# A change to a kernel

A Trainium2 kernel in raw Bass. Each change is traced through the code before it is run; then its result is given, and at the end why.

## The inputs

From the reference program:

~~~python
D_MODEL = 1024
BATCH = 1
SEQ = 256
DEPTH = 1
DEC_BATCH = 1
DEC_SEQ = 1024
PAST_LEN = 128
D_MIX = D_MODEL
CONV_W = D_MIX // 2
CONV_K = 3
N_HEADS = 4
V_DIM = (D_MIX // 2) // N_HEADS
QK_DIM = V_DIM // 2
QK_W = N_HEADS * QK_DIM
V_W = N_HEADS * V_DIM
N_GATES = 4
CHUNK = 128
N_EXPERTS = 16
EXPERT_FF = 1024
CAPACITY_FACTOR = 2
EPS = 1e-6
SPLITS = (CONV_W, 2 * CONV_W, 3 * CONV_W,
          3 * CONV_W + QK_W, 3 * CONV_W + 2 * QK_W,
          3 * CONV_W + 2 * QK_W + V_W, 3 * CONV_W + 2 * QK_W + 2 * V_W)
D_IN = 3 * CONV_W + 2 * QK_W + 2 * V_W + N_GATES * N_HEADS
kernel_name = "hybrid_conv_mlstm_ec_moe_encoder"
_drawn_inputs = setup_inputs
def setup_inputs(seed: int = 0) -> dict:
    key = jax.random.key(seed)
    ks = jax.random.split(key, 16)
    f32 = jnp.float32
    x_prompt = jax.random.normal(ks[0], (BATCH, SEQ, D_MODEL), f32)
    x_sample = jax.random.normal(ks[1], (DEC_BATCH, DEC_SEQ, D_MODEL), f32)
    norm1_g = 1.0 + 0.05 * jax.random.normal(ks[2], (DEPTH, D_MODEL), f32)
    w_in = jax.random.normal(ks[3], (DEPTH, D_MODEL, D_IN), f32) * D_MODEL ** -0.5
    conv_w = jax.random.normal(ks[4], (DEPTH, CONV_K, CONV_W), f32) * CONV_K ** -0.5
    i_bias = 0.1 * jax.random.normal(ks[5], (DEPTH, 2, N_HEADS), f32)
    f_bias = jnp.linspace(3.0, 6.0, N_HEADS, dtype=f32)[None, None, :] + \
        0.1 * jax.random.normal(ks[6], (DEPTH, 2, N_HEADS), f32)
    gate_bias = jnp.stack([i_bias[:, 0], f_bias[:, 0], i_bias[:, 1], f_bias[:, 1]], axis=1)
    head_norm_g = 1.0 + 0.05 * jax.random.normal(ks[7], (DEPTH, V_W), f32)
    w_out = jax.random.normal(ks[8], (DEPTH, D_MIX, D_MODEL), f32) * D_MIX ** -0.5
    norm2_g = 1.0 + 0.05 * jax.random.normal(ks[9], (DEPTH, D_MODEL), f32)
    w_router = jax.random.normal(ks[10], (DEPTH, D_MODEL, N_EXPERTS), f32) * D_MODEL ** -0.5
    w_gate = jax.random.normal(ks[11], (DEPTH, N_EXPERTS, D_MODEL, EXPERT_FF), f32) * D_MODEL ** -0.5
    w_up = jax.random.normal(ks[12], (DEPTH, N_EXPERTS, D_MODEL, EXPERT_FF), f32) * D_MODEL ** -0.5
    w_down = jax.random.normal(ks[13], (DEPTH, N_EXPERTS, EXPERT_FF, D_MODEL), f32) * EXPERT_FF ** -0.5
    final_g = 1.0 + 0.05 * jax.random.normal(ks[14], (D_MODEL,), f32)
    return {"x_prompt": x_prompt, "x_sample": x_sample, "norm1_g": norm1_g, "w_in": w_in,
            "conv_w": conv_w, "gate_bias": gate_bias, "head_norm_g": head_norm_g, "w_out": w_out,
            "norm2_g": norm2_g, "w_router": w_router, "w_gate": w_gate, "w_up": w_up,
            "w_down": w_down, "final_g": final_g}
def setup_inputs(seed=0):
    import zlib
    import numpy as np
    out = dict(_drawn_inputs(seed))
    spreads = {}
    factors = {'head_norm_g': 2.889, 'norm2_g': 3.206}
    for name, (base, spread) in spreads.items():
        noise = np.random.default_rng([zlib.crc32(name.encode()), seed]).standard_normal(out[name].shape)
        drawn = base * np.exp(spread * noise) if base else spread * noise
        out[name] = __import__('jax').numpy.asarray(drawn.astype(out[name].dtype))
    for name, factor in factors.items():
        out[name] = (out[name] * factor).astype(out[name].dtype)
    return out
~~~

## The kernel

This version passes the check below. Parts that the changes do not touch are left out, as marked.

~~~python
from contextlib import ExitStack
import concourse.bass as bass
from concourse import mybir
ALU = mybir.AluOpType
ACT = mybir.ActivationFunctionType
AX_X = mybir.AxisListType.X
F32 = mybir.dt.float32
F32R = mybir.dt.float32r
BF16 = mybir.dt.bfloat16
U32 = mybir.dt.uint32
P = 128
NEG = -1.0e30
# ... lines 13 to 22 left out
def hybrid_conv_mlstm_moe(nc, x_prompt, x_sample, norm1_g, w_in, conv_w, gate_bias, head_norm_g, w_out,
                          norm2_g, w_router, w_gate, w_up, w_down, final_g, y_prompt, y_sample):
    D = x_prompt.shape[2]
    SP_, SS_ = x_prompt.shape[1], x_sample.shape[1]
    T = SP_ + SS_
    KD = D // P
# ... lines 29 to 31 left out
    H = gate_bias.shape[2]
# ... lines 33 to 39 left out
    CAPP, CAPS = 2 * SP_ // NE, 2 * SS_ // NE
    NC = CAPP + CAPS
    EPS = 1e-6
    VA = DV + 1
    VPAD = DV + 2
# ... lines 45 to 67 left out
    CH = 256
# ... lines 69 to 101 left out
    CHG = CH + 4 * H
# ... lines 103 to 109 left out
    with out:
        def sem(name):
            return out.enter_context(nc.semaphore(name))
        def keep(name, shape, dt=F32):
            return out.enter_context(nc.sbuf_tensor(name, shape, dt))
        psum = out.enter_context(nc.psum_tensor("psum", [P, 8, 512], F32))
# ... lines 116 to 120 left out
        def stage_buffers(specs, *inner):
            got = {}
            with ExitStack() as s:
                for n, shape, dt in specs:
                    got[n] = s.enter_context(nc.sbuf_tensor(n, shape, dt))
                for part in inner:
                    with ExitStack() as t:
                        for n, shape, dt in part:
                            got[n] = t.enter_context(nc.sbuf_tensor(n, shape, dt))
# ... lines 130 to 158 left out
        LOW, HIGH, EVERY = 0, 1, slice(0, KD)
# ... lines 160 to 182 left out
        scan_small = [("negm", [P, 2, 2 * H, P], F32), ("SD", [P, 2 * H, P], F32), ("hgc", [P, H], F32),
                      ("g2c", [P, KD], F32), ("wr", [P, KD, NE], F32), ("sm", [P, 2, 16], F32),
                      ("ms", [P, 2, 3, H + 1], F32), ("nlm", [P, 2], F32)]
        scan_in = [("kTs", [P, 2, 2, P], F32), ("qz", [P, 2, H, P], F32), ("vs", [P, 2, H, VPAD], F32),
                   ("inter", [P, 2, 4, P], F32), ("sts", [P, 2, 2, 2, VPAD], F32)]
        scan_work = [("E", [P, 2, 2 * H, P], F32), ("qs", [P, 2 * H, P], F32), ("hb", [P, H, DV], F32),
# ... lines 189 to 196 left out
        QUARTERS = SP_ // KD
# ... lines 198 to 212 left out
        SEL = PROMPT + NE
        AFF = keep("AFF", [SEL, SS_ // 2])
        GV = keep("GV", [SEL, P])
        GI = keep("GI", [SEL, P], U32)
# ... lines 217 to 234 left out
            [("spare", [P, KD * 2 * NC], F32)])
        xc = (f["xc0"], f["xc1"])
        spare = f["spare"]
        same_token = spare[:, 2 * D:2 * D + P]
        fs = spare[:, 2 * D + P:2 * D + P + 4 * NT].rearrange("p (a n) -> p a n", a=4)
        fl = spare[:, 2 * D + 2 * P:2 * D + 2 * P + 10].rearrange("p (a n) -> p a n", a=5)
        eps = spare[:, 2 * D + 2 * P + 32:2 * D + 2 * P + 33]
        gains = colS[:, :, :].rearrange("p a c -> p (a c)")
        gf, gfq = gains[:, 0:D], gains[:, D:D + CH]
        FINAL = [0, 1, 8, 9, 2, 3, 4, 5, 6, 7]
        FINAL_BATCHES = [(0, 4), (4, NT)]
        def final_tile(n):
            if n < 8:
                return f["eraw"][:, n // 2, D * (n % 2):D * (n % 2) + D]
            return spare[:, D * (n - 8):D * (n - 8) + D]
        S = {n: sem("s_" + n) for n in (
            "bar act_ch dve_ch pool_ch "
            "x_in0 x_in1 x_in2 x_in3 x_in4 g1_in g1_small const zeroed small_in sumsq rooted xn_done xT_ps hn_hi hn_lo hn_nar "
            "w_in0 w_in1 gT_ps w_hid w_hi w_lo w_nar proj ev_act ev_dve st0 st1 st2 st3 "
            "soft rows_t rows_exp rows_nat rows_out colT_ps "
            "cst_in dcb_in col_done wo_in0 wo_in4 wo_in5 wo_in6 wo_in7 wo_hi wo_lo l1_0 l1_1 kT_ps wk_done u_ps st_upd st_out0 st_out1 "
            "ld0 ld1 ldm0 ldm1 ld_mix0 ld_mix1 ld_x0 ld_x1 padded qs_done s_ps e_exp e_done sd_done num_ps router "
            "den_done hb_done ht_done hsum mix_done mixT_ps mxh_done mxl_done o_ps x1_done "
            "x1_out0 x1_out1 sum2 tk_done tk_out0 tk_out1 xT_ps2 xT_done "
            "lg_part part_done lg_ps lgmax exps aff_done choiceT_ps topk sel_done "
            "er0 er1 er2 er3 er4 er5 er6 er7 ehi elo idx_cp gath gath_p exT_ps xc_hi xc_lo xb_done "
            "gu_ps gu_add sg_done hid_done hc_hi hc_lo hb_bf dn_ps y_done scat settled "
            "conv_done cvl_done aff_out g2b_in tk_scaled gf_in f_in0 f_in1 f_in2 f_in3 f_in4 f_sum f_root f_y f_out f_out_p f_gath f_same f_row f_sq f_quart f_done f_set").split()}
        x_in = (S["x_in0"], S["x_in1"], S["x_in2"], S["x_in3"], S["x_in4"])
        w_ind, stg = (S["w_in0"], S["w_in1"]), (S["st0"], S["st1"], S["st2"], S["st3"])
        l1, ld = (S["l1_0"], S["l1_1"]), (S["ld0"], S["ld1"])
        ldm = (S["ldm0"], S["ldm1"])
        ld_mix, ld_x = (S["ld_mix0"], S["ld_mix1"]), (S["ld_x0"], S["ld_x1"])
        wo_in, st_out = (S["wo_in0"], S["wo_in4"], S["wo_in5"], S["wo_in6"], S["wo_in7"]), (S["st_out0"], S["st_out1"])
        x1_out, tk_out = (S["x1_out0"], S["x1_out1"]), (S["tk_out0"], S["tk_out1"])
        er = (S["er0"], S["er1"], S["er2"], S["er3"], S["er4"], S["er5"], S["er6"], S["er7"])
        f_in = (S["f_in0"], S["f_in1"], S["f_in2"], S["f_in3"], S["f_in4"])
        def barrier(eng, k):
            eng.drain().then_inc(S["bar"], 1)
            eng.wait_ge(S["bar"], 5 * k)
        def arrive(eng):
            eng.drain().then_inc(S["bar"], 1)
        def rows_of(row):
            return row.partition_broadcast(P).rearrange("p a n -> p (a n)")
        seqs = [(0, NTP), (NTP, NT)]
        fwd = list(range(NT))
        bwd = [c for lo, hi in seqs for c in range(hi - 1, lo - 1, -1)]
        starts = [lo for lo, _ in seqs]
        def natural(ap2, lo, hi):
            return ap2[:, lo * P:hi * P]
        def reverse(ap2, lo, hi):
            return ap2[:, hi * P - 1:lo * P - 1:-1] if lo else ap2[:, hi * P - 1::-1]
        ORDER = list(range(NTP, NT)) + list(range(NTP))
        NS = NT - NTP
        def tokens_of(n):
            return slice(ORDER[n] * P, (ORDER[n] + 1) * P)
        NLD = 7
        def logit_bank(m):
            return 5 if m < NS else m - NS + 2
        def joint(m):
            return m >= NS
        LATE = NS - 1
        def by_half(h):
            return 2 * (h % 2) + h // 2
        def colslot(c, q):
            return 3 * c + q
        NB = 12
        TOKEN_BANK, FIRST_BANKS = 7, (7, 6, 5)
        def raw_slot(s, j):
            return (4 * s + j) % RAW
        def raw_loads(s, j):
            return (4 * s + j) // RAW + s
        def gate_up_tiles(t2):
            return t2.rearrange("p (k n) -> p k n", k=KD)
        def token_slots(x, g):
            if g < 2:
                return x[:, 4 * g:4 * g + 4, 0:CAPS]
            return x[:, :, CAPS:NC].rearrange("p (j c) t -> p c j t", c=2)
        def token_psum(bank, g):
            if g < 2:
                return psum[:, bank, :].rearrange("p (k t) -> p k t", k=4)
            return psum[:, bank, 0:CH].rearrange("p (c j t) -> p c j t", c=2, j=4)
        block = out.enter_context(nc.Block())
        @block.sync
        def _(sp):
            def load_tokens(i):
                lo, hi = BATCHES[i]
                for n in range(lo, hi):
                    sp.dma_start(b["xa"][:, n, :], x_chunk[n]).then_inc(x_in[i], 16)
            def load_chunk(j):
                if j >= 2:
                    sp.wait_ge(S["w_lo"], j - 1)
                col = chunks[j][1]
                sp.dma_start(b["wraw"][:, j % 2, :, :], w_in[0, :, col:col + CH]
                             .rearrange("(k p) n -> p k n", p=P)).then_inc(w_ind[j % 2], 16)
            load_tokens(0)
            with nc.allow_non_contiguous_dma(reason="gains and gate columns"):
                sp.dma_start(b["g1c"][:, :], norm1_g[0].rearrange("(k p) -> p k", p=P)).then_inc(S["g1_in"], 16)
                sp.dma_start(b["graw"][:, :, :], w_in[0, :, c_gates:c_gates + 4 * H]
                             .rearrange("(k p) n -> p k n", p=P)).then_inc(S["g1_in"], 16)
            load_chunk(0)
            sp.wait_ge(w_ind[0], 16)
            for i in range(1, len(BATCHES)):
                load_tokens(i)
            load_chunk(1)
            sp.wait_ge(S["zeroed"], 1)
            with nc.allow_non_contiguous_dma(reason="biases and taps"):
                for row, g in ((0, 0), (32, 2), (64, 1), (96, 3)):
                    sp.dma_start(b["gbias"][row:row + H, 0:1], gate_bias[0, g, :]
                                 .rearrange("(h a) -> h a", a=1)).then_inc(S["small_in"], 16)
                for k in range(3):
                    sp.dma_start(b["cw"][:, k, :], conv_w[0, k, :].rearrange("(c p) -> p c", p=P)
                                 ).then_inc(S["small_in"], 16)
            def load_state_step(i):
                if i == 0:
                    sp.wait_ge(S["colT_ps"], 3)
                    sp.wait_ge(S["rows_out"], 16 * 6)
                    with nc.allow_non_contiguous_dma(reason="decays by head"):
                        for half in range(2):
                            for dr in range(2):
                                for pr in range(2):
                                    r = 4 * dr + 2 * pr + half
                                    sp.dma_start(b["dcb"][64 * half:64 * half + 64, dr, pr, :],
                                                 decay_d[r:r + 1, :].partition_broadcast(64)
                                                 .rearrange("p a n -> p (a n)")).then_inc(S["dcb_in"], 16)
                    for q in range(NST):
                        sp.wait_ge(stg[q], 16 * len([g for g in after_v if stage_no[g] % NST == q]))
                if i >= 2:
                    sp.wait_ge(S["u_ps"], i - 1)
                for dr, c in ((0, fwd[i]), (1, bwd[i])):
                    t = slice(c * P, (c + 1) * P)
                    sp.dma_start(b["kT1"][:, i % 2, dr, :, :], qk_d[2:4, :, t].rearrange("r p t -> p r t")
                                 ).then_inc(l1[i % 2], 16)
                    sp.dma_start(b["v1"][:, i % 2, dr, :, 0:DV], v_d[t, :].rearrange("t (h n) -> t h n", h=H)
                                 ).then_inc(l1[i % 2], 16)
            step_after = [5, 5] + [pgroups[g][0] + 2 for g in STATE_AT[:NT - 3]]
            for j in range(NCH + 1):
                for i in range(NT - 1):
                    if step_after[i] == j - 1:
                        load_state_step(i)
                if 2 <= j < NCH:
                    load_chunk(j)
            def stored(i):
                for q in range(NST):
# ... lines 379 to 384 left out
            def load_scan(n):
# ... lines 386 to 388 left out
                sp.dma_start(d["kTs"][:, s, :, :], qk_d[2:4, :, t].rearrange("r p t -> p r t")).then_inc(ld[s], 16)
                for half in range(2):
                    rows = slice(64 * half, 64 * half + 64)
                    sp.dma_start(d["qz"][rows, s, half::2, :], qk_d[0:2, rows, t].rearrange("r p t -> p r t")
                                 ).then_inc(ld[s], 16)
                    sp.dma_start(d["inter"][rows, s, :, :], inter_d.rearrange("(r a) t -> a r t", a=2)[half, :, t]
# ... lines 395 to 446 left out
            def load_weights(e, s, first=False):
                for j in range(NB):
                    if first and j == 0:
                        sp.wait_ge(S["o_ps"], 2 * NT)
                    if first and j == 4:
                        for q in range(2):
                            sp.wait_ge(tk_out[q], 16 * (NT // 2))
                    if first and j == 6:
# ... lines 455 to 457 left out
                    elif not first and j < 4:
                        sp.wait_ge(S["elo"], NB * e + j - 7)
                    elif not first:
# ... lines 461 to 471 left out
            load_weights(0, 0, first=True)
# ... lines 473 to 489 left out
        @block.gpsimd
        def _(pool):
# ... lines 492 to 508 left out
            def store_group(i):
# ... lines 510 to 522 left out
                if i == COLUMNS_AT - 1:
                    pool.wait_ge(S["rows_nat"], 1)
                    pool.wait_ge(S["rows_exp"], 9)
                    with nc.allow_non_contiguous_dma(reason="one decay a chunk"):
                        for dr in range(2):
                            rows, dst = slice(32 * dr, 32 * dr + H), slice(4 * dr, 4 * dr + 4)
                            pool.dma_start(negm_d[dst, :], b["R"][rows, 4, :]).then_inc(S["rows_out"], 16)
                            pool.dma_start(inter_d[dst, :], b["R"][rows, 3, :]).then_inc(S["rows_out"], 16)
                            last = (P - 1, 0)[dr]
                            pool.dma_start(decay_d[dst, :], b["R"][rows, 3, last::P][:, 0:NT]
# ... lines 533 to 538 left out
            def select_causal(n):
                pool.wait_ge(S["e_exp"], n + 1)
                for dr, sign in ((0, 1), (1, -1)):
                    e = d["E"][:, n % 2, H * dr:H * dr + H, :]
# ... lines 543 to 545 left out
            def scale_queries(n):
# ... lines 547 to 550 left out
                for dr in range(2):
                    for half in range(2):
                        q = pool.tensor_tensor(d["qs"][:, H * dr + half:H * dr + H:2, :], d["qz"][:, s, half::2, :],
                                               d["inter"][:, s, 2 * dr:2 * dr + 2, :], ALU.mult)
                q.then_inc(S["qs_done"], 1)
            def late_tokens(m):
# ... lines 557 to 561 left out
                pool.tensor_tensor(d["tk"][:, m % 2, :], d["tk"][:, m % 2, :], g2b, ALU.mult
# ... lines 563 to 568 left out
            for i in range(in_last[0]):
# ... lines 570 to 573 left out
                if i == STATE_AT[-1]:
                    for s in range(2):
                        pool.wait_ge(st_out[s], 32 * (NT // 2))
                    pool.memset(d["qz"][:, :, :, :], 0.0).then_inc(S["padded"], 1)
# ... lines 578 to 640 left out
            def expert(e, first=False, last=False):
# ... lines 642 to 646 left out
                if first:
# ... lines 648 to 657 left out
            expert(0, first=True)
# ... lines 659 to 690 left out
        @block.scalar
        def _(act):
# ... lines 693 to 800 left out
            for i in range(NT, len(pgroups)):
# ... lines 802 to 811 left out
                if i == of_chunk[1][1]:
                    r = slice(64, GATE_ROWS)
# ... lines 814 to 832 left out
            def exponentials(n):
# ... lines 834 to 838 left out
                for r in range(2 * H):
                    dr, h = r // H, r % H
                    i = act.activation(d["E"][:, n % 2, r, :], d["negm"][:, n % 2, r, :], ACT.Exp,
# ... lines 842 to 968 left out
            def prompt_list():
                act.wait_ge(S["topk"], 1)
                first, gates = GI[PROMPT:SEL, CAPS - CAPP:CAPS], GV[PROMPT:SEL, CAPS - CAPP:CAPS]
                for j in range(4):
                    i = act.activation(GIF[PROMPT:SEL, CAPP * j:CAPP * (j + 1)], first, ACT.Copy, scale=4.0,
# ... lines 974 to 978 left out
            def high(e, s, h3, j, first=False):
# ... lines 980 to 982 left out
                elif not first and j < 2:
                    act.wait_ge(S["gu_ps"], 8 * e)
                elif not first:
# ... lines 986 to 1018 left out
            def expert(e, s, h3, first=False, last=False):
# ... lines 1020 to 1022 left out
                if not first:
                    y_out(e - 1)
                high(e, s, h3, 5, first)
# ... lines 1026 to 1050 left out
            expert(0, 0, 0, first=True)
# ... lines 1052 to 1071 left out
        @block.vector
        def _(dve):
            ch = Chain(dve, S["dve_ch"])
            def inverse_root(r, v, t):
                ch(dve.tensor_scalar(v, v, EPS, None, ALU.add))
                ch(dve.tensor_scalar(r.bitcast(U32), v.bitcast(U32), -0.5, float(0x5f3759df), ALU.mult, ALU.add))
                c = 1.0
                for _ in range(3):
                    ch(dve.tensor_tensor(t, r, r, ALU.mult))
                    ch(dve.tensor_tensor(t, t, v, ALU.mult))
                    ch(dve.scalar_tensor_tensor(r, t, -3.0 * c * c, r, ALU.add, ALU.mult))
                    c = -2.0 * c ** 3
                ch(dve.tensor_scalar(r, r, 1.0 / c, None, ALU.mult))
            def polish(r, v, t):
                ch(dve.reciprocal(r, r))
                ch(dve.tensor_tensor(t, r, r, ALU.mult))
                ch(dve.scalar_tensor_tensor(t, t, -0.5, v, ALU.mult, ALU.mult))
                ch(dve.scalar_tensor_tensor(r, t, 1.5, r, ALU.add, ALU.mult))
# ... lines 1090 to 1101 left out
            def scale_rows(lo, hi):
                for n in range(lo, hi):
                    dve.tensor_scalar(b["xa"][:, n, :], b["xa"][:, n, :], b["st1"][:, 1, n:n + 1], None, ALU.mult
                                      ).then_inc(S["xn_done"], 1)
            def split_low(j, k0=0, k1=KD):
# ... lines 1107 to 1110 left out
                for k in range(k0, k1):
                    w = dve.scalar_tensor_tensor(wnar[j % 2][:, LOW, k, 0:CH], b["wraw"][:, j % 2, k, :],
                                                 b["g1c"][:, k:k + 1], whi[j % 2][:, k, 0:CH].bitcast(F32),
                                                 ALU.mult, ALU.subtract)
# ... lines 1115 to 1117 left out
            dve.tensor_tensor(b["graw"][:, :, :], b["graw"][:, :, :], b["g1c"][:, :].rearrange("p (k a) -> p k a", a=1)
                              .to_broadcast([P, KD, 4 * H]), ALU.mult).then_inc(S["g1_small"], 1)
# ... lines 1120 to 1122 left out
            for k in range(4):
                w = dve.tensor_scalar(b["whi0"][:, k, 0:CH], b["wraw"][:, 0, k, :], b["g1c"][:, k:k + 1], None, ALU.mult)
# ... lines 1125 to 1153 left out
            def gate_rows():
                dve.wait_ge(S["zeroed"], 5)
                dve.wait_ge(S["soft"], 1)
                r = slice(64, GATE_ROWS)
# ... lines 1158 to 1166 left out
                for c in range(NT):
                    t = slice(c * P, (c + 1) * P)
# ... lines 1169 to 1172 left out
                for c in range(NT):
                    t = slice(c * P, (c + 1) * P)
# ... lines 1175 to 1184 left out
                dve.tensor_scalar(b["R"][0:H, 4, :], b["MM"][0:H, :], -1.0, None, ALU.mult)
                for lo, hi in seqs:
                    dve.tensor_copy(reverse(b["R"][32:32 + H, 0, :], lo, hi), natural(b["LI"][32:32 + H, :], lo, hi))
                    i = dve.tensor_scalar(reverse(b["R"][32:32 + H, 4, :], lo, hi),
                                          natural(b["MM"][32:32 + H, :], lo, hi), -1.0, None, ALU.mult)
# ... lines 1190 to 1192 left out
                                  .to_broadcast([ROWS, NT, P]), by_chunk(b["MM"]), ALU.subtract
                                  ).then_inc(S["rows_t"], 1)
                dve.tensor_tensor(b["LF"][:, :], b["LF"][:, :], b["MM"][:, :], ALU.add).then_inc(S["rows_t"], 1)
            def weigh_keys(i):
                if i == 0:
                    dve.memset(b["v1"][:, :, :, :, DV:VPAD], 1.0)
                    dve.memset(b["ST"][:, 1, :, :, :], 0.0)
                    dve.memset(b["ST"][:, 0, :, :, :], 0.0).then_inc(S["st_upd"], 1)
                    dve.wait_ge(S["st_upd"], 1)
                    dve.wait_ge(S["col_done"], 3)
                    dve.wait_ge(S["dcb_in"], 16 * 8)
                dve.wait_ge(S["kT_ps"], i + 1)
                for dr, c in ((0, fwd[i]), (1, bwd[i])):
                    w = colS[:, colslot(c, 1), 32 * dr:32 * dr + H].rearrange("p (h a) -> p h a", a=1)
                    k = dve.tensor_tensor(b["wk"][:, dr, :, :], psum[:, 0, dr * QK:(dr + 1) * QK]
                                          .rearrange("p (h n) -> p h n", h=H), w.to_broadcast([P, H, DK]), ALU.mult)
                k.then_inc(S["wk_done"], 1)
            def update_states(i):
                dve.wait_ge(S["u_ps"], i + 1)
                if True:
                    if i >= 1:
                        dve.wait_ge(st_out[(i - 1) % 2], 32 * ((i - 1) // 2 + 1))
                    for dr, c in ((0, fwd[i]), (1, bwd[i])):
                        for pr in range(2):
                            new = b["ST"][:, (i + 1) % 2, dr, pr, 0:VA]
                            if i + 1 in starts:
                                k = dve.memset(new, 0.0)
                            else:
                                k = dve.scalar_tensor_tensor(new, b["ST"][:, i % 2, dr, pr, 0:VA],
                                                             b["dcb"][:, dr, pr, c:c + 1],
                                                             psum[:, 1 + dr, VPAD * pr:VPAD * pr + VA],
                                                             ALU.mult, ALU.add)
                    k.then_inc(S["st_upd"], 1)
                    dve.wait_ge(S["st_upd"], i + 2)
            both_halves, half = slice(0, HALF2 + NE), SS_ // 2
            def choose(rows, width, count, r0, r1):
                for r in range(r0, r1):
                    best = GV[rows, 8 * r:8 * r + 8]
                    ch(dve.max(best, AFF[rows, 0:width]))
                    ch.later(dve.max_index(GI[rows, 8 * r:8 * r + 8], best, AFF[rows, 0:width]))
                    if (r + 1) * 8 < count:
                        ch(dve.match_replace(AFF[rows, 0:width], best, AFF[rows, 0:width], -2.0))
            def residual(n, h):
                dve.wait_ge(S["o_ps"], 2 * n + h + 1)
                if h == 0:
                    dve.wait_ge(ld_x[n % 2], 16 * (n // 2 + 1))
                    if n >= 2:
                        dve.wait_ge(x1_out[n % 2], 16 * (n // 2))
                        if n - 2 < LATE:
                            dve.wait_ge(S["tk_done"], n - 1)
                        else:
                            dve.wait_ge(S["tk_scaled"], 1)
                    else:
                        for q in range(NST):
                            dve.wait_ge(stg[q], 16 * len([g for g in staged if stage_no[g] % NST == q]))
                dve.tensor_tensor(d["x1"][:, n % 2, 512 * h:512 * h + 512], psum[:, 6 + h, :],
                                  d["xs"][:, n % 2, 512 * h:512 * h + 512], ALU.add).then_inc(S["x1_done"], 1)
            def decayed_scores(n):
                dve.wait_ge(S["e_done"], n + 1)
                dve.wait_ge(S["s_ps"], n + 1)
                if n >= 1:
                    dve.wait_ge(S["num_ps"], n)
                for dr in range(2):
                    i = dve.tensor_tensor(d["SD"][:, H * dr:H * dr + H, :], psum[:, 0, :]
                                          .rearrange("p (h t) -> p h t", h=H), d["E"][:, n % 2, H * dr:H * dr + H, :],
                                          ALU.mult)
                i.then_inc(S["sd_done"], 1)
            def out_low(k):
                dve.wait_ge(S["wo_hi"], k + 1)
                dve.scalar_tensor_tensor(out_lo(k), out_raw(k), d["hgc"][:, k - 4:k - 3] if k >= 4 else 1.0,
                                         out_hi(k).bitcast(F32), ALU.mult, ALU.subtract).then_inc(S["wo_lo"], 1)
            def router_weights():
                dve.wait_ge(S["cst_in"], 16 * 3)
                dve.memset(router[:, :, NE:QUARTERS], 0.0)
                dve.tensor_tensor(router[:, :, 0:NE], d["wr"][:, :, :], d["g2c"][:, :].rearrange("p (k a) -> p k a", a=1)
                                  .to_broadcast([P, KD, NE]), ALU.mult)
                ch(dve.tensor_tensor(expert_sum, ident[:, 0:NE], ident[:, QUARTERS:QUARTERS + NE], ALU.add))
                for j in (2, 3):
                    i = dve.tensor_tensor(expert_sum, expert_sum, ident[:, QUARTERS * j:QUARTERS * j + NE], ALU.add)
                    if j == 2:
                        ch(i)
                i.then_inc(S["router"], 1)
            def denominators(n):
                s = n % 2
                dve.wait_ge(S["num_ps"], n + 1)
                den = psum[:, 1:5, 0:2 * VPAD].rearrange("p a (b c) -> p a b c", c=VPAD)[:, :, :, DV]
                floor = colS[:, colslot(ORDER[n], 2), :]
                low, inv = d["sm"][:, s, 8:16], d["sm"][:, s, 0:8]
                for dr in range(2):
                    i = dve.scalar_tensor_tensor(low[:, 4 * dr:4 * dr + 4].rearrange("p (a c) -> p a c", a=2),
                                                 den[:, 2 * dr:2 * dr + 2, :], -1.0,
                                                 floor[:, 32 * dr:32 * dr + H].rearrange("p (c a) -> p a c", a=2),
                                                 ALU.mult, ALU.max)
                ch(i)
                ch(dve.tensor_tensor(low.rearrange("p (a c) -> p a c", a=4), den,
                                     low.rearrange("p (a c) -> p a c", a=4), ALU.max))
                dve.reciprocal(inv, low).then_inc(S["den_done"], 1)
            def head_sums(n):
                dve.wait_ge(S["den_done"], n + 1)
                dve.wait_ge(S["hb_done"], n + 1)
                if n >= 1:
                    dve.wait_ge(S["hsum"], n)
                for h in range(H):
                    i = dve.scalar_tensor_tensor(d["ht"][:, h, :],
                                                 psum[:, 1 + h % 2, VPAD * (h // 2):VPAD * (h // 2) + DV],
                                                 d["sm"][:, n % 2, by_half(h):by_half(h) + 1], d["hb"][:, h, :], ALU.mult, ALU.add)
                i.then_inc(S["ht_done"], 1)
            def conv_low(n):
                s = n % 2
                dve.wait_ge(S["mxh_done"], 2 * n + 1)
                dve.tensor_tensor(mxl[:, s, 0:4, :], cvs[:, s, :, :], mxh[:, s, 0:4, :].bitcast(F32), ALU.subtract
                                  ).then_inc(S["cvl_done"], 1)
            def head_roots(n):
                s, m = n % 2, n - 2
                dve.wait_ge(S["hsum"], n + 1)
                if n >= 2:
                    dve.wait_ge(S["sum2"], m + 1)
                    inverse_root(d["ms"][:, s, 1, :], d["ms"][:, s, 0, :], d["ms"][:, s, 2, :])
                    logit_bias(m)
                else:
                    inverse_root(d["ms"][:, s, 1, 0:H], d["ms"][:, s, 0, 0:H], d["ms"][:, s, 2, 0:H])
            def head_mix(n):
                s = n % 2
                dve.wait_ge(ld_mix[s], 16 * 2 * (n // 2 + 1))
                if n >= 1:
                    dve.wait_ge(S["mixT_ps"], n)
                for h in range(H):
                    i = dve.scalar_tensor_tensor(d["mix"][:, h, :], d["ht"][:, h, :], d["ms"][:, s, 1, h:h + 1],
                                                 og[:, s, h * DV:(h + 1) * DV], ALU.mult, ALU.mult)
# ... lines 1322 to 1334 left out
            def logit_bias(m):
                dve.tensor_tensor(logit_max[:, m, 0:1], d["nlm"][:, m % 2:m % 2 + 1], d["ms"][:, m % 2, 1, H:H + 1], ALU.mult
                                  ).then_inc(S["lgmax"], 1)
            def affinities(m):
                dve.wait_ge(S["exps"], m + 1)
                ch(dve.reciprocal(logit_max[:, m, 2:3], logit_max[:, m, 1:2]))
                dve.tensor_scalar(aff[:, m, :], aff[:, m, :], logit_max[:, m, 2:3], None, ALU.mult
                                  ).then_inc(S["aff_done"], 1)
            def tokens_out(m):
# ... lines 1344 to 1348 left out
                dve.scalar_tensor_tensor(d["tk"][:, q, :], d["x1"][:, q, :], d["ms"][:, q, 1, H:H + 1], g2b,
                                         ALU.mult, ALU.mult).then_inc(S["tk_done"], 1)
            split_low(2)
            gate_rows()
            for j in range(3, NCH):
# ... lines 1354 to 1369 left out
                for i in of_chunk[j]:
# ... lines 1371 to 1380 left out
                    if kind == "u":
                        dve.wait_ge(S["ev_act"], ev_at[of_chunk[j - 1][-1]][1])
                        dve.tensor_tensor(b["CU"][:, m, t0 + off:t0 + off + w], src, b["gcS"][:, m, t0:t0 + w], ALU.mult
                                          ).then_inc(S["ev_dve"], 1)
                        if i in (of_chunk[j][2], of_chunk[j][5]):
                            dve.wait_ge(S["ev_dve"], ev_at[i][1])
                            for s0, n, o in ((0, SP_, 0), (SP_, SS_, 2)):
# ... lines 1388 to 1390 left out
                                ch(dve.tensor_scalar(cv, x[0], tap[0], None, ALU.mult))
                                ch(dve.scalar_tensor_tensor(cv, x[1], tap[1], cv, ALU.mult, ALU.add))
                                ch(dve.scalar_tensor_tensor(cv, x[2], tap[2], cv, ALU.mult, ALU.add))
                            if j == NCH - 2 and m == 1:
                                dve.sem_inc(S["conv_done"], 1)
                    else:
# ... lines 1397 to 1399 left out
                        dve.tensor_tensor(b["stage"][:, s % NST, 0:w], src, b["CV"][:, m, t0:t0 + w], ALU.mult
# ... lines 1401 to 1422 left out
            for n in range(NT + 2):
# ... lines 1424 to 1446 left out
                if n == NT - 1:
# ... lines 1448 to 1450 left out
                    last = slice(half - P, half)
# ... lines 1452 to 1470 left out
            choose(slice(0, SEL), half, CAPS, 12, CAPS // 8)
# ... lines 1472 to 1477 left out
            ch(dve.tensor_tensor(GIF[0:NE, :], GIF[0:NE, :], from_first[:, :], ALU.mult))
# ... lines 1479 to 1504 left out
            def hidden(e, p, first):
                dve.wait_ge(S["sg_done"], 4 * e + p + 1)
                if not first:
                    dve.wait_ge(S["dn_ps"], 4 * e + p - 3)
                dve.tensor_tensor(f["hid"][:, 2 * p:2 * p + 2, :], f["sg"][:, :, :], f["gu"][:, p % 2, :, 1, :], ALU.mult
# ... lines 1510 to 1522 left out
            def expert(e, s, first=False, last=False):
                for p in range(4):
# ... lines 1525 to 1537 left out
                    hidden(e, p, first)
# ... lines 1539 to 1542 left out
            expert(0, 0, first=True)
# ... lines 1544 to 1548 left out
            def scale_final(k0, k1):
                for k in range(k0, k1):
                    y = final_tile(FINAL[k])
                    dve.scalar_tensor_tensor(y, y, fs[:, 1, k:k + 1], gf, ALU.mult, ALU.mult).then_inc(S["f_y"], 1)
            (_, first), (_, _) = FINAL_BATCHES
            dve.wait_ge(S["f_sum"], first)
            inverse_root(fs[:, 1, 0:first], fs[:, 0, 0:first], fs[:, 2, 0:first])
            scale_final(0, first)
            dve.wait_ge(S["f_sum"], NT)
            ch(dve.tensor_scalar(fs[:, 3, first:NT], fs[:, 0, first:NT], EPS, None, ALU.add))
            dve.wait_ge(S["f_root"], 1)
            polish(fs[:, 1, first:NT], fs[:, 3, first:NT], fs[:, 2, first:NT])
            scale_final(first, NT - 2)
# ... lines 1562 to 1564 left out
            dve.scalar_tensor_tensor(f["yp"][:, :], psum[:, 6, 0:CH], f["gcol"][:, 1:2], f["xgp"][:, :],
                                     ALU.mult, ALU.add).then_inc(S["f_row"], 1)
            for h in range(2):
                c = slice(512 * h, 512 * h + 512)
                dve.scalar_tensor_tensor(f["yt"][:, c], psum[:, 4 + h, :], f["gcol"][:, 0:1], f["xg"][:, c],
                                         ALU.mult, ALU.add).then_inc(S["f_row"], 1)
# ... lines 1571 to 1576 left out
            dve.scalar_tensor_tensor(f["yp"][:, :], f["yp"][:, :], fl[:, 1, 1:2], gfq, ALU.mult, ALU.mult
                                     ).then_inc(S["f_done"], 1)
            dve.scalar_tensor_tensor(f["yt"][:, :], f["yt"][:, :], fl[:, 1, 0:1], gf, ALU.mult, ALU.mult
                                     ).then_inc(S["f_done"], 1)
        @block.tensor
        def _(pe):
            pe.wait_ge(S["const"], 1)
            def transpose_tokens(n):
                pe.wait_ge(S["xn_done"], n + 1)
                if n >= 2:
                    pe.wait_ge(S["hn_lo"], n - 1)
                for k in range(KD):
                    i = pe.transpose(psum[:, 2 * (n % 2) + k // 4, (k % 4) * P:(k % 4 + 1) * P],
                                     b["xa"][:, n, k * P:(k + 1) * P], ident[:, :])
                i.then_inc(S["xT_ps"], 1)
            def transpose_keys(i):
                pe.wait_ge(l1[i % 2], 16 * 4 * (i // 2 + 1))
                if i == 0:
                    pe.wait_ge(S["col_done"], 3)
                else:
                    pe.wait_ge(S["wk_done"], i)
                for dr in range(2):
                    for pr in range(2):
                        tr = pe.transpose(psum[:, 0, dr * QK + pr * P:dr * QK + (pr + 1) * P],
                                          b["kT1"][:, i % 2, dr, pr, :], ident[:, :])
                tr.then_inc(S["kT_ps"], 1)
            def chunk_sums(i):
                pe.wait_ge(S["wk_done"], i + 1)
                if i >= 1:
                    pe.wait_ge(S["st_upd"], i + 1)
                for dr in range(2):
                    for pr in range(2):
                        for half in range(2):
                            h = 2 * pr + half
                            mm = pe.matmul(psum[64 * half:64 * half + 64, 1 + dr, VPAD * pr:VPAD * pr + VA],
                                           b["wk"][:, dr, h, :], b["v1"][:, i % 2, dr, h, 0:VA], start=True, stop=True)
                mm.then_inc(S["u_ps"], 1)
            def project(n, h, k0=0, k1=KD):
                if k0 == 0 and h == 0:
                    pe.wait_ge(S["cvl_done"], n + 1)
                if k0 == 0 and n >= 1:
                    pe.wait_ge(S["xT_done"], 2 * (n - 1) + h + 1)
                c = slice(512 * h, 512 * h + 512)
                with_x = joint(n) and (n, h) != (NS, 0)
                for k in range(k0, k1):
                    if n == 0:
                        pe.wait_ge(S["wo_lo"], k + 1)
                    if k == 4:
                        pe.wait_ge(S["mxl_done"], n + 1)
                    xh, xl = mxh[:, n % 2, k, :], mxl[:, n % 2, k, :]
                    wh, wl = out_hi(k)[:, c], out_lo(k)[:, c]
                    for a, (x, w) in enumerate(((xh, wh), (xh, wl), (xl, wh))):
                        mm = pe.matmul(psum[:, 6 + h, :], x, w,
                                       start=(k == 0 and a == 0), stop=(k == KD - 1 and a == 2 and not with_x))
                if k1 == KD:
                    if with_x:
                        pe.wait_ge(ld_x[n % 2], 16 * (n // 2 + 1))
                        mm = pe.matmul(psum[:, 6 + h, :], ident[:, :], d["xs"][:, n % 2, c], start=False, stop=True)
                    mm.then_inc(S["o_ps"], 1)
            def scores(n):
                pe.wait_ge(ld[n % 2], 16 * NLD * (n // 2 + 1))
                if n >= 1:
                    pe.wait_ge(S["sd_done"], n)
                for h in range(H):
                    mm = pe.matmul(psum[:, 0, h * P:(h + 1) * P], d["kTs"][:, n % 2, h // 2, :],
                                   d["qz"][:, n % 2, h, :], start=True, stop=True)
                mm.then_inc(S["s_ps"], 1)
            def transpose_rows(m, h):
                pe.wait_ge(S["x1_done"], 2 * m + h + 1)
                for k in range(4):
                    tr = pe.transpose(psum[:, 6 + h, k * P:(k + 1) * P],
                                      d["x1"][:, m % 2, 512 * h + k * P:512 * h + (k + 1) * P], ident[:, :])
                tr.then_inc(S["xT_ps2"], 1)
            def logit_products(m):
                pe.wait_ge(S["xT_done"], 2 * m + 2)
                if m == 0:
                    pe.wait_ge(S["router"], 1)
                if joint(m):
                    pe.wait_ge(S["ht_done"], NT)
                else:
                    pe.wait_ge(S["mxl_done"], m + 2)
                for k in range(KD):
                    rows = slice(QUARTERS * (k % 4), QUARTERS * (k % 4 + 1))
                    mm = pe.matmul(psum[rows, logit_bank(m), SP_:SP_ + P], router[:, k, :], d["xT"][:, k, :],
                                   start=(k < 4), stop=(k >= 4))
                mm.then_inc(S["lg_part"], 1)
            def logits(m):
                pe.wait_ge(S["part_done"], m + 1)
                pe.matmul(psum[:, logit_bank(m), 0:NE], quarter_sums, expert_sum, start=True, stop=True).then_inc(S["lg_ps"], 1)
            def transpose_affinities(i):
                return pe.transpose(psum[0:NE, (0, 4)[i // 4], (i % 4) * P:(i % 4 + 1) * P], aff[:, i, :], ident[:, :])
            def numerators(n):
                pe.wait_ge(S["sd_done"], n + 1)
                pe.wait_ge(S["qs_done"], n + 1)
                if n >= 1:
                    pe.wait_ge(S["ht_done"], n)
                def numerator(dr, h):
                    return psum[:, 1 + 2 * dr + h % 2, VPAD * (h // 2):VPAD * (h // 2) + VA]
                for dr in range(2):
                    for h in range(H):
                        pe.matmul(numerator(dr, h), d["SD"][:, H * dr + h, :], d["vs"][:, n % 2, h, 0:VA],
                                  start=(h < 2), stop=False, skip_group_check=True)
                for dr in range(2):
                    for h in range(H):
                        rows = slice(64 * (h % 2), 64 * (h % 2) + 64)
                        mm = pe.matmul(numerator(dr, h), d["qs"][rows, H * dr + h, :],
                                       d["sts"][rows, n % 2, dr, h // 2, 0:VA],
                                       start=False, stop=(h >= 2), skip_group_check=True)
                mm.then_inc(S["num_ps"], 1)
            def transpose_heads(n):
                if n >= 2:
                    pe.wait_ge(S["exps"], n - 1)
                if n >= 1:
                    pe.wait_ge(S["mxl_done"], n)
                else:
                    pe.wait_ge(S["ev_dve"], ev_at[NG - 1][1])
                pe.wait_ge(S["mix_done"], n + 1)
                for h in range(H):
                    tr = pe.transpose(psum[:, 5, h * P:(h + 1) * P], d["mix"][:, h, :], ident[:, :])
                tr.then_inc(S["mixT_ps"], 1)
            def weight_columns(i):
                j, kind, _, m, _, _ = pgroups[i]
                if j == 0:
                    return slice(0, CHG)
                return slice(0, CH) if kind in ("v", "o") else slice(m * P, (m + 1) * P)
            def result(i):
                j, _, _, _, _, w = pgroups[i]
                return psum[:, bank(i), 0:CHG] if j == 0 else psum[:, bank(i), 0:w]
# ... lines 1705 to 1707 left out
            def high_part(i, first):
# ... lines 1709 to 1716 left out
                for k in range(KD):
# ... lines 1718 to 1720 left out
                    mm = pe.matmul(result(i), lhs, rhs, start=(first and k == 0), stop=(not first and k == KD - 1))
                return mm
            def low_first_tiles():
                pe.wait_ge(S["w_nar"], 1)
                for g, of_x, of_w in ((0, LOW, HIGH), (0, HIGH, LOW), (1, HIGH, LOW), (1, LOW, HIGH)):
# ... lines 1726 to 1730 left out
                    for k in range(KD):
                        mm = pe.matmul(result(g), narrow(of_x, k, g * P, P), wnar[0][:, of_w, k, 0:CHG], start=False,
                                       stop=(k == KD - 1 and (g, of_x) in ((0, HIGH), (1, LOW))))
                    if (g, of_x) in ((0, HIGH), (1, LOW)):
                        mm.then_inc(S["proj"], 1)
            def low_part(i, first):
# ... lines 1737 to 1744 left out
                for k in range(KD):
                    for of_x, of_w in ((LOW, HIGH), (HIGH, LOW)):
# ... lines 1747 to 1749 left out
                        mm = pe.matmul(result(i), lhs, rhs, start=(first and k == 0 and of_x == LOW),
                                       stop=(not first and k == KD - 1 and of_x == HIGH))
                return mm
# ... lines 1753 to 1861 left out
            def token_columns(e, g, bank):
# ... lines 1863 to 1868 left out
                rows = [f["xg"][:, k * P:(k + 1) * P] for k in range(4 * g, 4 * g + 4)] if g < 2 else \
                       [f["xgp"][:, c * P:(c + 1) * P] for c in range(2)]
                for k, x in enumerate(rows):
# ... lines 1872 to 1878 left out
            def low_products(o, j, c, xb):
                lo = gate_up_tiles(f["elo"][:, j % RING, :])
                for k in range(KD):
                    mm = pe.matmul(o[:, NC:2 * NC], lo[:, k, c], xb[:, k, :], start=False, stop=(k == KD - 1),
                                   skip_group_check=True)
                return mm
            def down(e, s, q):
                j = 8 + q
                last = q == 3
                def full_columns(kk, h):
                    return slice(kk * D + 512 * h, kk * D + 512 * h + 512)
                def high_rows():
                    for kk in range(2):
                        for a in range(2):
                            for h in range(2):
                                mm = pe.matmul(psum[:, 4 + h, :], f["hc"][:, 2 * q + kk, a, :],
# ... lines 1895 to 1897 left out
                    return mm
# ... lines 1899 to 1904 left out
                def prompt_rows():
                    for kk in range(2):
                        k = 2 * q + kk
                        for i in range(4):
                            c = slice(kk * D + CH * i, kk * D + CH * (i + 1))
                            mm = pe.matmul(psum[CAPP * i:CAPP * (i + 1), 6, 0:CH], f["hid"][:, k, CAPS:NC],
                                           f["eraw"][:, raw_slot(s, j), c], start=(k == 0), stop=(k == KF - 1))
                    return mm
# ... lines 1913 to 1931 left out
            def expert(e, s, first=False, last=False):
                pe.wait_ge(S["xc_lo"], 3 * e + 3)
                pe.wait_ge(S["xb_done"], e + 1)
                for p in range(4):
                    pe.wait_ge(S["ehi"], NB * e + 2 * p + 2)
                    for m in range(2):
                        i = 2 * p + m
                        pe.wait_ge(S["gu_add"], 8 * e + i + 1)
                        c = slice(m * P, (m + 1) * P)
# ... lines 1941 to 1944 left out
                        for a in range(2):
                            mm = low_products(psum[:, 2 * (i % 2) + a, :], 2 * p + a, c, f["xb"][:, s, :, :])
                        mm.then_inc(S["gu_ps"], 1)
                        if i in (1, 4, 6) and not last:
                            token_columns(e + 1, (1, 4, 6).index(i), TOKEN_BANK)
                if not first:
# ... lines 1951 to 1953 left out
            expert(0, 0, first=True)
# ... lines 1955 to 1980 left out
~~~

## The check

Each version is built for the chip and then run in the instruction-level simulator with its race detector on. The run must end, and the outputs must be finite and agree with the reference within bounds. A version can fail by a data race, a semaphore race, a deadlock, NaN or inf, wrong values, a read of memory that it has not written, or a refusal by the build. The simulator fills memory that was never written with NaN and refuses most reads of bytes that still belong to an earlier tile.

## Change 1, to the kernel above

~~~diff
--- before.py
+++ after.py
@@ -294,6 +294,7 @@
         def joint(m):
             return m >= NS
         LATE = NS - 1
+        ODD_SCORES = 512 - P
         def by_half(h):
             return 2 * (h % 2) + h // 2
         def colslot(c, q):
@@ -1252,10 +1253,12 @@
                 dve.wait_ge(S["s_ps"], n + 1)
                 if n >= 1:
                     dve.wait_ge(S["num_ps"], n)
+                even = psum[:, 0, 0:2 * P].rearrange("p (h t) -> p h t", h=2)
+                odd = psum[:, 1:3, ODD_SCORES:ODD_SCORES + P]
                 for dr in range(2):
-                    i = dve.tensor_tensor(d["SD"][:, H * dr:H * dr + H, :], psum[:, 0, :]
-                                          .rearrange("p (h t) -> p h t", h=H), d["E"][:, n % 2, H * dr:H * dr + H, :],
-                                          ALU.mult)
+                    for first, s in ((0, even), (1, odd)):
+                        heads = slice(H * dr + first, H * dr + H, 2)
+                        i = dve.tensor_tensor(d["SD"][:, heads, :], s, d["E"][:, n % 2, heads, :], ALU.mult)
                 i.then_inc(S["sd_done"], 1)
             def out_low(k):
                 dve.wait_ge(S["wo_hi"], k + 1)
@@ -1638,8 +1641,10 @@
                 if n >= 1:
                     pe.wait_ge(S["sd_done"], n)
                 for h in range(H):
-                    mm = pe.matmul(psum[:, 0, h * P:(h + 1) * P], d["kTs"][:, n % 2, h // 2, :],
-                                   d["qz"][:, n % 2, h, :], start=True, stop=True)
+                    rows = slice(64 * (h % 2), 64 * (h % 2) + 64)
+                    out = psum[:, 1 + h // 2, ODD_SCORES:ODD_SCORES + P] if h % 2 else psum[:, 0, h // 2 * P:(h // 2 + 1) * P]
+                    mm = pe.matmul(out, d["kTs"][rows, n % 2, h // 2, :], d["qz"][rows, n % 2, h, :],
+                                   start=True, stop=True)
                 mm.then_inc(S["s_ps"], 1)
             def transpose_rows(m, h):
                 pe.wait_ge(S["x1_done"], 2 * m + h + 1)
~~~

### Trace

1. Hunks in order.
 - `ODD_SCORES = 512 - P` is 384.
 - `decayed_scores` now reads even heads from bank 0, columns 0 to 255, and odd heads from banks 1 and 2, columns 384 to 511. Four multiplies replace two, and the last still increments `sd_done`.
 - `scores` now contracts 64 rows per head. Even heads write bank 0. Head 1 writes bank 1 and head 3 writes bank 2, at columns 384 to 511. No wait is added or removed.

2. Do the placements agree? In `scores`, h=0 goes to bank 0 columns 0:128, h=2 to 128:256, h=1 to bank `1 + 0` = 1, and h=3 to bank `1 + 1` = 2. In `decayed_scores`, `even` is split as (h t) with h=2, so its entries are heads 0 and 2. `odd` has shape [P, 2, 128] over banks 1 and 2, so its entries are heads 1 and 3. `slice(H*dr + first, H*dr + H, 2)` gives 0,2 / 1,3 for dr=0 and 4,6 / 5,7 for dr=1. All eight SD slots are written, as `numerators` requires through `d["SD"][:, H * dr + h, :]`.

3. Does half the contraction give the same sum? The loads put `qk_d[0:2, rows, t]` into `d["qz"][rows, s, half::2, :]`, so head h has data only in rows 64*(h%2) to +63. The other rows come from the zero memset of `qz`. `kTs[rows, s, h//2]` holds the same pair's half. Dropping rows that multiply by zero changes nothing.

4. Are the operands legal? lhsT and rhs both start at partition 0 or 64, and the output is 128 partitions by 128 fp32 inside one bank. Each VectorE multiply has one PSUM input and one SBUF input. The `out` name is local to `scores`, and the local `s` and `first` have no later use in `decayed_scores`.

5. Row tiles: the Trainium skill's PSUM page says that two TensorE writes from different row tiles of one tiling mode to one bank and quadrant collide. Within `scores`, rows 0-63 write only bank 0 and rows 64-127 write only banks 1 and 2. Against `numerators`, bank 1 gets its row-0 tile writes from heads 0 and 2 of dr=0. Head 3 of dr=0 and four dr=1 matmuls follow on banks 2, 3 and 4, so at least six matmuls separate the last bank-1 write from score head 1 if scores come next. The full-K SD products share both row halves. No collision is shown here.

6. Do the new starts damage an accumulation? `start=True` in bank 1 clears written-bits over that whole bank. The numerators of one call form an unbroken block on the queue: `start=(h < 2)` to `stop=(h >= 2)`. Scores fall before or after the block, and clearing does not touch data. Numerator columns are 0 to 259 (VPAD = 130, two slots), so 384 to 511 is disjoint. A later start in these banks without `skip_group_check` already exists: `logits` starts in bank 2 for m=8.

7. First trip: are banks 1 and 2 free for `scores(0)`? `chunk_sums` writes them and `update_states` reads them. `scores(0)` waits for all seven loads of chunk `ORDER[0]` = 2, whose `sts` includes the backward state. `bwd` is 1,0,9,...,2, so that state needs the last update, i=8. The store and load waits themselves are left out, but the data dependence needs them. Projection evacuations from these banks cannot be placed from the printed lines.

8. Steady state: who else reads banks 1 and 2? `denominators(n)` reads `psum[:, 1:5, ...]`, and `head_sums(n)` reads `psum[:, 1 + h % 2, ...]`, exactly banks 1 and 2. Before the change, `scores` wrote bank 0 alone, whose only scan reader is `decayed_scores`. That is why its sole release is `pe.wait_ge(S["sd_done"], n)`. Writers of banks 1 to 4 carry another: `numerators(n)` has `pe.wait_ge(S["ht_done"], n)`. The changed `scores` lacks it.

9. Take n=1. `scores(1)` waits for `ld1` at 112 and `sd_done` >= 1, which comes from `decayed_scores(0)`. `numerators(0)` also needs `sd_done` >= 1.
 - If `scores(1)` is issued after `numerators(0)`, then `num_ps` = 1 releases `denominators(0)` and later `head_sums(0)`. The VectorE reads of banks 1 and 2 in `denominators(0)` meet PE writes to columns 384 on, and nothing in `scores` orders them.
 - Disjoint columns do not help: the skill's PSUM page says two engines on one bank and quadrant collide whatever the address.

10. The other placement, `scores(1)` before `numerators(0)`, has no earlier scan reader but `decayed_scores(0)`, which the wait for `sd_done` >= 1 covers. For n=2 before `numerators(1)`, `sd_done` >= 2 comes from `decayed_scores(1)`. If that precedes `head_sums(0)` on VectorE, the reads of banks 1 and 2 still run against the write. If it follows `head_sums(0)`, the wait on `sd_done` covers them and the change is safe.

11. Which order holds? The loop bodies on both queues are left out. Could another PE wait cover it? `transpose_heads(n-1)` waits for `mix_done`, which implies `head_sums(n-1)` is over. Scores placed after it would be covered. The printed `ht_done` wait in `numerators(n)` would be redundant if `decayed_scores(n)` always followed `head_sums(n-1)`, since `sd_done` is awaited beside it. Its presence hints at pipelining of scores ahead of the head sums, but does not prove it.

12. Middle and last trips: n=5 repeats step 9 with `sd_done` >= 5 and reads of chunk 4 or 3. At n=9 the pattern is the same. The joint `logit_products`, which uses banks 2 and 3, waits for `ht_done` NT = 10, so later users of these banks are protected explicitly.

13. `decayed_scores(n)` reading banks 1 and 2: `num_ps` >= n places it after `numerators(n-1)`, and `numerators(n)` waits for `sd_done` n+1. That side closes.

14. Weighing: values, shapes and operand rules hold. The open fault is PE writing banks 1 and 2 under a wait meant only for bank 0, while VectorE reads the previous chunk's numerators there. The hidden loop order could close it, but the printed waits do not. The forecast is a PSUM bank conflict between `scores` and `denominators` or `head_sums`, with a pass as the main alternative.

Verdict before the run: it fails with a data race (chance of passing: 39 in 100).

### Result

The version failed with a data race.

~~~text
PsumBankConflict: PSUM bank conflict (core 0): PE WRITE(psum) and the earlier PE WRITE(psum) both use PSUM bank 1, partitions 0-31, and nothing orders them: the earlier instruction is PE instruction #2331 and engine PE is only synchronized with PE instructions through #2296. PSUM collision: two Tensor Engine matmuls from different row tiles (stationary operands at SBUF partitions 0 and 64, tiling mode 64x128) write the same PSUM bank quadrant (partitions 0-127 and 0-127) without ordering. The PE array runs different row tiles of one tiling mode concurrently; on trn2 this is NRT error 1004 (PSUM_COLLISION) at 4 or more fp32 columns per matmul and silently wrong sums at 1-2 columns.
Prior Instruction I-6847 :  PE Matmult out=[dt.float32@psum_set+642:[[4096, 128], [1, 129]]] in=[dt.float32@sts_set+130:[[1040, 64], [1, 129]], dt.float32@qs_set+256:[[1024, 64], [1, 128]]] start_tensor_calc=False stop_tensor_calc=True tile_size=(64, 128) tile_position=(0, 0) 
Current Instruction I-6856 :  PE Matmult out=[dt.float32@psum_set+896:[[4096, 128], [1, 128]]] in=[dt.float32@qz_set+66176:[[1024, 64], [1, 128]], dt.float32@kTs_set+33024:[[512, 64], [1, 128]]] start_tensor_calc=True stop_tensor_calc=True tile_size=(64, 128) tile_position=(64, 0) 
~~~

## Why change 1 failed

Another version passed the same check. Against the failing version:

~~~diff
--- before.py
+++ after.py
@@ -294,7 +294,6 @@
         def joint(m):
             return m >= NS
         LATE = NS - 1
-        ODD_SCORES = 512 - P
         def by_half(h):
             return 2 * (h % 2) + h // 2
         def colslot(c, q):
@@ -315,7 +314,7 @@
             if g < 2:
                 return psum[:, bank, :].rearrange("p (k t) -> p k t", k=4)
             return psum[:, bank, 0:CH].rearrange("p (c j t) -> p c j t", c=2, j=4)
-        block = out.enter_context(nc.Block())
+        block = out.enter_context(nc.Block(no_gpsimd_drain=True))
         @block.sync
         def _(sp):
             def load_tokens(i):
@@ -1253,12 +1252,10 @@
                 dve.wait_ge(S["s_ps"], n + 1)
                 if n >= 1:
                     dve.wait_ge(S["num_ps"], n)
-                even = psum[:, 0, 0:2 * P].rearrange("p (h t) -> p h t", h=2)
-                odd = psum[:, 1:3, ODD_SCORES:ODD_SCORES + P]
                 for dr in range(2):
-                    for first, s in ((0, even), (1, odd)):
-                        heads = slice(H * dr + first, H * dr + H, 2)
-                        i = dve.tensor_tensor(d["SD"][:, heads, :], s, d["E"][:, n % 2, heads, :], ALU.mult)
+                    i = dve.tensor_tensor(d["SD"][:, H * dr:H * dr + H, :], psum[:, 0, :]
+                                          .rearrange("p (h t) -> p h t", h=H), d["E"][:, n % 2, H * dr:H * dr + H, :],
+                                          ALU.mult)
                 i.then_inc(S["sd_done"], 1)
             def out_low(k):
                 dve.wait_ge(S["wo_hi"], k + 1)
@@ -1641,10 +1638,8 @@
                 if n >= 1:
                     pe.wait_ge(S["sd_done"], n)
                 for h in range(H):
-                    rows = slice(64 * (h % 2), 64 * (h % 2) + 64)
-                    out = psum[:, 1 + h // 2, ODD_SCORES:ODD_SCORES + P] if h % 2 else psum[:, 0, h // 2 * P:(h // 2 + 1) * P]
-                    mm = pe.matmul(out, d["kTs"][rows, n % 2, h // 2, :], d["qz"][rows, n % 2, h, :],
-                                   start=True, stop=True)
+                    mm = pe.matmul(psum[:, 0, h * P:(h + 1) * P], d["kTs"][:, n % 2, h // 2, :],
+                                   d["qz"][:, n % 2, h, :], start=True, stop=True)
                 mm.then_inc(S["s_ps"], 1)
             def transpose_rows(m, h):
                 pe.wait_ge(S["x1_done"], 2 * m + h + 1)
~~~

The changed `scores` puts head 1 in bank 1: `1 + h // 2` is 1 for h=1, with `rows` 64 to 127. `numerators` uses bank 1 for heads 0 and 2 of dr=0, whose `qs` products contract rows 0 to 63.

The offsets identify the pair. 642 = 512 + 130 with `qs_set+256` is head 2, dr=0, and `sts_set+130` lies in slot 0, so the chunk n is even. 896 = 512 + 384 with `qz_set+66176` (64·1024 + 512 + 128) is head 1 in slot 1, likely `scores(n+1)`.

`scores(n+1)` waits for `sd_done` n+1. `numerators(n)` waits for that same count, so the wait says nothing about its matmuls.

The rule comes from the message and the PSUM page: different row tiles of one tiling mode may not write one bank quadrant unless software orders them. Queue order is not enough.

The repair's `psum[:, 0, h * P:(h + 1) * P]` and full 128-row operands remove the row-64 score write from bank 1. That cures the fault. In the passing kernel, `h % 2` also keeps row-0 and row-64 `qs` products in different banks.

On a chip the page measured error 1004 for such overlaps. Whether this pair, six matmuls apart if the ids are consecutive, really overlaps in time is not run.

The trace in hindsight. The outcome was reached by a wrong cause: step 14 names "a PSUM bank conflict between `scores` and `denominators` or `head_sums`", but the reported pair is two PE writes.

Step 5 is false in its end, "No collision is shown here". Its count of six matmuls between agrees with ids 6847 and 6856 if the gap holds two waits, but matmuls between give no order across row tiles.

Step 5 had the reported pair in hand and let it go; step 8 saw bank 1 written under a wait meant for bank 0, but looked only at its readers. Steps 10 and 11 rested on left-out loops. Step 10's "the change is safe" is false as well: with `scores(2)` ahead of `numerators(1)`, score head 1 and the row-0 `qs` products of `numerators(1)` both write bank 1, and no printed wait orders them. The result settles the issue order of step 9 for this pair.

The VectorE fault of step 9 likely also exists and was not reported. The passing version lacks it, because its `scores` writes bank 0 only.

To carry over. When a matmul is cut to half its contraction rows, list for each PSUM bank quadrant it writes the row tile of every other matmul of the same tiling mode into that bank quadrant, and find the wait or explicit drain that orders each pair from different row tiles; distance on the queue is not one.
